# A change to a kernel

A Trainium2 kernel in raw Bass. Each change is traced through the code before it is run; then its result is given, and at the end why.

## The inputs

From the reference program:

~~~python
D_MODEL = 1024
BATCH = 1
SEQ = 256
DEPTH = 2
D_MIX = D_MODEL
CONV_W = D_MIX // 4
CONV_K = 31
POOL_W = D_MIX // 4
POOL_WINDOWS = (2, 4, 8, 16)
POOL_G = 4
POOL_GW = POOL_W // POOL_G
HEAD_DIM = 64
ATTN_W = D_MIX // 2
N_HEADS = ATTN_W // HEAD_DIM
IDX_HEADS = 4
IDX_DIM = 64
TOPK_MAX = 256
Q_BLOCK = 128
ROPE_THETA = 10000.0
PLE_DIM = 256
EPS = 1e-6
SPLITS = (CONV_W, CONV_W, CONV_W,
          POOL_W, POOL_W,
          ATTN_W, ATTN_W, ATTN_W, ATTN_W,
          IDX_HEADS * IDX_DIM, IDX_DIM, IDX_HEADS)
D_IN = 3 * CONV_W + 2 * POOL_W + 4 * ATTN_W + IDX_HEADS * IDX_DIM + IDX_DIM + IDX_HEADS
CTX_LEN = 256
GRID_W = 64
NEG_INF = -1e30
GLA_HEADS = 6
GLA_DK = 32
GLA_DV = 64
GLA_LOWRANK = 16
GLA_TAU = 16.0
GLA_CHUNK = 16
ROPE_BASE = 10000.0
SC_WIDTH = 256
SC_GROUPS = 4
NA_HEADS = 6
NA_DH = 64
NA_WIN_ROWS = 8
NA_WIN_COLS = 16
FFN_DIM = 2816
GLA_QK = GLA_HEADS * GLA_DK
GLA_V = GLA_HEADS * GLA_DV
NA_W = NA_HEADS * NA_DH
_drawn_inputs = setup_inputs
def setup_inputs(seed=0):
    out = dict(first_inputs(seed))
    for name, value in second_inputs(seed + 1).items():
        if name != "x":
            out[name + "_2"] = value
    return out
def setup_inputs(seed=0):
    import zlib
    import numpy as np
    out = dict(_drawn_inputs(seed))
    spreads = {}
    factors = {'conv_dw_b': 4.73,
     'conv_ln_b': 8.0,
     'conv_pw_b': 5.814,
     'pool_b': 6.271,
     'gla_wg2_fw_2': 2.916,
     'gla_bg_fw_2': 8.0,
     'gla_wg2_bw_2': 2.872,
     'gla_bg_bw_2': 8.0,
     'gla_norm_g_2': 6.386,
     'sc_conv_b_2': 8.0,
     'na_rpb_2': 64.0,
     'ffn_conv_b_2': 7.119,
     'norm_ffn_g_2': 2.962}
    for name, (base, spread) in spreads.items():
        noise = np.random.default_rng([zlib.crc32(name.encode()), seed]).standard_normal(out[name].shape)
        drawn = base * np.exp(spread * noise) if base else spread * noise
        out[name] = __import__('jax').numpy.asarray(drawn.astype(out[name].dtype))
    for name, factor in factors.items():
        out[name] = (out[name] * factor).astype(out[name].dtype)
    return out
~~~

## The kernel

This version passes the check below. Parts that the changes do not touch are left out, as marked.

~~~python
from contextlib import ExitStack
import numpy as np
import concourse.bass as bass
from concourse import mybir
F32 = mybir.dt.float32
F32R = mybir.dt.float32r
ALU = mybir.AluOpType
ACT = mybir.ActivationFunctionType
AX_X = mybir.AxisListType.X
P = 128
T = 256
TC = 512
TT = T // P
D = 1024
KS = D // P
DEPTH = 2
UNIT = 1024
# ... lines 18 to 28 left out
NATIVE_FROM = Z1["pin"]
# ... lines 30 to 32 left out
ROWS1 = (2, 5, 9, 12)
# ... lines 34 to 38 left out
GH, GDK, GDV = 6, 32, 64
# ... lines 40 to 42 left out
CH = 32
# ... lines 44 to 52 left out
def param_columns():
    cols, at = {}, 0
    def add(name, n):
        nonlocal at
        cols[name] = at
        at += n
# ... lines 59 to 63 left out
    for l in range(DEPTH):
        for name, n in (("nmix", KS), ("nffn", KS), ("bada", 48), ("glag", 1), ("scw", 6), ("scbias", 2),
                        ("fw", 3 * 2 * FT), ("fb", 2 * FT)):
            add(f"{name}{l}", n)
    add("fin2", KS)
    add("cvec", 2 * KS)
# ... lines 70 to 125 stand in the diff
def build(nc, ws, prm, cc, c1, c2, xt, ptin, mat1, wgp, nab, out):
    with ExitStack() as ctx:
        sems = {}
        def S(name):
            if name not in sems:
                sems[name] = ctx.enter_context(nc.semaphore(name))
            return sems[name]
        def sb(stack, name, shape, dt=F32):
            return stack.enter_context(nc.sbuf_tensor(name, shape, dt))
# ... lines 135 to 137 left out
        RAWB = sb(ctx, "RAWB", [P, RAW, UNIT])
        WHI = sb(ctx, "WHI", [P, SPL, UNIT], F32R)
        WLO = sb(ctx, "WLO", [P, SPL, UNIT], F32R)
        CST = sb(ctx, "CST", [P, NCC])
# ... lines 142 to 148 stand in the diff
            return CST[:, a:a + n]
        def prm_col(name, i=0, n=1):
            a = PC[name] + i
            return PRM[:, a:a + n]
# ... lines 153 to 218 left out
        bank = [ctx.enter_context(nc.psum_tensor(f"bank{i}", [P, 512], F32)) for i in range(8)]
# ... lines 220 to 227 left out
        def bl(ap, n):
            return ap.unsqueeze(2).broadcast_to([ap.shape[0], ap.shape[1], n])
# ... lines 230 to 259 left out
        def state(kind, j, h):
            if j == 2:
                at = 1536 + P * kind + GDV * (h - 4)
            else:
                at = (512 * j if kind < 2 else 1024 + T * j) + T * (kind % 2) + GDV * h
            return SZ[:, at:at + GDV]
# ... lines 266 to 272 stand in the diff
            def next_tile(self):
# ... lines 274 to 278 left out
        def ends_pair(it, uc=False):
# ... lines 280 to 283 left out
        def _(sp):
            for k in range(KS // 2):
# ... lines 286 to 297 stand in the diff
        @block.gpsimd
        def _(pool):
            me = Side(pool, "pool")
            pool.dma_start(CST[:], cc).then_inc(S("ld_cst"), 16)
            nc.gpsimd.memset(CV2[:], 0.0).then_inc(S("cv_zeroed"), 1)
# ... lines 303 to 351 left out
        def _(pe):
# ... lines 353 to 357 left out
            def unit():
                u = me.u
                me.u += 1
# ... lines 361 to 384 stand in the diff
                b = me.next_tile() if b is None else b
# ... lines 386 to 388 left out
                order = list(order or range(slabs))
                for i, s in enumerate(order):
# ... lines 391 to 399 left out
                    if i % 8 == 7 and i != slabs - 1:
                        ins.then_inc(S("unit_done"), 1)
                ins.then_inc(S("unit_done"), 1)
                read_by(b, freed)
# ... lines 404 to 410 stand in the diff
                    ins = nc.tensor.matmul(bank[b][:, 0:T], RAWB[:, u % RAW, s * P:(s + 1) * P], Y1[:, s, :],
                                           start=(s == 0), stop=(s == KS - 1))
                ins.then_inc(S("unit_done"), 1)
# ... lines 414 to 467 left out
                    ins = nc.tensor.matmul(bank[4][:, 0:n], cst("ones"), sq[:, s, 0:n], start=(s == 0), stop=(s == KS - 1))
# ... lines 469 to 477 left out
                    nc.tensor.matmul(bank[4][:, 0:n], cst("ones"), sq[:, k, 0:n], start=(k == 0), stop=False)
# ... lines 479 to 481 left out
                    ins = nc.tensor.matmul(bank[4][:, 0:n], cst("ones"), sq[:, last + k, 0:n], start=False, stop=(k == 1))
                ins.then_inc(S("ms_ready"), 1)
                read_by(4, "ms_eps")
            def attention(items, score, p, pt_bank, out, uc=False, between=None):
                n = len(items)
# ... lines 487 to 497 stand in the diff
# ... lines 498 to 508 left out
                                ins = nc.tensor.transpose(bank[b][:, c0 + k * P:c0 + (k + 1) * P], p[:, j % 3, e, k * P:(k + 1) * P], cst("ident"))
# ... lines 510 to 526 left out
            for l in range(DEPTH):
# ... lines 528 to 553 left out
                def index(i):
                    qt, h, b = i // IDXH, i % IDXH, 6 + i % 2
                    nk = P * (qt + 1)
                    if b in held:
                        pe.wait_ge(*held[b])
                    ins = nc.tensor.matmul(bank[b][:, 0:nk], Z[half(h), Z1["qi"] + h // 2, qt * P:(qt + 1) * P],
                                           Z[half(h), Z1["kiwi"], 0:nk], start=True, stop=True)
                    ins.then_inc(S("idx_ready"), 1)
                    read_by(b, "idx_freed")
# ... lines 563 to 638 left out
                        ins = nc.tensor.matmul(bank[b][:, 0:T], cst("ones256"), src[:, k, :], start=(k == 0), stop=(k == 1))
# ... lines 640 to 651 left out
                def ple():
                    hi, lo = unit()
                    for j in range(4):
# ... lines 655 to 662 left out
                        ins.then_inc(S("unit_done" if j == 3 else "ple_ready"), 1)
                        read_by(b, "ple_freed")
                for t in range(NZ1):
                    b = t % 4 if t < ATTEND_FROM - 1 else t % 2
                    if t < NATIVE_FROM:
# ... lines 668 to 678 stand in the diff
# ... lines 679 to 707 left out
            for l in range(DEPTH):
# ... lines 709 to 775 left out
                            ins = nc.tensor.transpose(bank[b][:, k * P:(k + 1) * P], KX[:, j, k * P:(k + 1) * P], cst("ident"))
# ... lines 777 to 809 left out
                def gated_tile(i):
                    pe.wait_ge(S("qd_ready"), me.nth("qd_ready"))
                    for j in range(3):
                        b = 4 if j == 2 else 2 * (i % 2) + j
                        if b in held:
                            pe.wait_ge(*held[b])
                        for c in range(NCH):
                            ins = nc.tensor.matmul(bank[b][key_rows(j, c), c * P:(c + 1) * P], keys(j, c, 2 * seqs)[:, i, :],
                                                   QD[:, i % 2, j, c * P:(c + 1) * P], start=True, stop=True)
                        ins.then_inc(S("a_ready"), 1)
                        read_by(b, "am_read")
# ... lines 821 to 863 left out
                            ins = nc.tensor.matmul(bank[4][:, 6 * i + 2 * k:6 * i + 2 * k + 2], OM[:, k, i * P:(i + 1) * P], cst("blk2"),
                                                   start=True, stop=True)
# ... lines 866 to 880 left out
                for i, name in enumerate(TILES2):
# ... lines 882 to 889 left out
                    if i == 15:
# ... lines 891 to 914 stand in the diff
                    if not uc:
# ... lines 916 to 923 left out
                def end_of_gated(i):
                    if i == 0:
# ... lines 926 to 931 stand in the diff
                    return nc.tensor.matmul(bk[:, 0:nk], ZB[half(e), Z2["nq"] + pr, o + qt * P:o + (qt + 1) * P],
                                            ZB[half(e), Z2["nk"] + pr, o:TC], start=True, stop=True)
                def pv2(j, it, bk):
                    pr, qt, nk, own = it
                    o, k0 = (T, 2) if own else (0, 0)
                    for kt in range(nk // P):
                        for e in range(2):
                            h = 2 * pr + e
                            ins = nc.tensor.matmul(bk[half(e), o + qt * P:o + (qt + 1) * P],
                                                   V2[:, k0 + kt, VW + h * 64:VW + (h + 1) * 64],
# ... lines 942 to 947 stand in the diff
                    stats_behind(m, n, SQ2)
                rows(5)
                fm_side_by_side(AHEAD, n, rhs, "up_freed", "x_split")
                columns(5)
# ... lines 952 to 960 stand in the diff
        @block.scalar
        def _(act):
            me = Side(act, "act")
            split = 0
            def A(out, in_, func=ACT.Copy, **kw):
# ... lines 966 to 992 stand in the diff
                    for c in range(n // T):
# ... lines 994 to 1001 stand in the diff
                A(ROWS[:], bank[b][:]).then_inc(S("rows_copied"), 1)
# ... lines 1003 to 1028 left out
            def softmax(items, lbuf, ptbuf, stb, scale, done, together, between=None):
# ... lines 1030 to 1052 left out
                for j in (n - 2, n - 1):
                    act.wait_ge(S("pv_done"), me.nth("pv_done"))
                    done(items[j])
# ... lines 1056 to 1073 stand in the diff
                for t in range(TT):
# ... lines 1075 to 1098 left out
                def silu(name, g0, n):
                    z = Z1[name]
                    act.wait_ge(S("z_freed"), zb + z + n)
                    for k in range(0, n, 2):
# ... lines 1103 to 1114 stand in the diff
                    if t == 5:
# ... lines 1116 to 1123 stand in the diff
                    if t == 8:
# ... lines 1125 to 1194 left out
                for m in range(KS + 2):
# ... lines 1196 to 1201 left out
                    if m >= 3 and m % 2 == 1:
# ... lines 1203 to 1210 stand in the diff
            act.wait_ge(S("pw_freed"), 2 * DEPTH)
            me.seen["z_freed"] = NZ1 * DEPTH
            for l in range(DEPTH):
                uc = l < DEPTH - 1
                n = TC if uc else T
                seqs = 2 if uc else 1
                if l == 0:
                    act.wait_ge(S("ld_ctx"), 16)
# ... lines 1219 to 1227 stand in the diff
                    for t in range(4):
# ... lines 1229 to 1287 left out
                for i in range(NFIRST, NZ2):
# ... lines 1289 to 1310 left out
                    if i == 13:
                        act.wait_ge(S("z_freed"), me.nth("z_freed", 13))
                        A(ZB[:, Z2["r"]:Z2["r"] + 3, 0:n], ZB[:, Z2["r"]:Z2["r"] + 3, 0:n], ACT.Silu).then_inc(S("rsilu_ready"), 1)
                    if i == 14:
                        for j in range(3):
                            act.wait_ge(S("kt_ready"), me.nth("kt_ready"))
                            for a, b in ((0, TC),) if uc else ((0, P), (T, TC)):
# ... lines 1318 to 1326 stand in the diff
                def end_of_gated(i):
# ... lines 1328 to 1341 left out
                        A(NHI[:, 5 + k, 0:n], OY[:, k, 0:n]).then_inc(S("xh_ready"), 1)
# ... lines 1343 to 1368 stand in the diff
                    if p >= 2:
# ... lines 1370 to 1375 left out
        def _(dve):
            me = Side(dve, "dve")
            V = nc.vector
# ... lines 1379 to 1404 stand in the diff
                    V.scalar_tensor_tensor(t, m, -0.5, g, ALU.mult, ALU.mult).then_inc(S("dve_chain"), 1)
# ... lines 1406 to 1408 left out
                    V.scalar_tensor_tensor(o, t, 1.5, g, ALU.add, ALU.mult).then_inc(S(last), 1)
                    dve.wait_ge(S(last), me.nth(last))
            def add_squares(m, n, sq):
# ... lines 1412 to 1417 left out
                V.tensor_tensor(sq[:, 0:2, 0:n], sq[:, 0:2, 0:n], sq[:, at:at + 2, 0:n], ALU.add).then_inc(S("sq_used"), 1)
# ... lines 1419 to 1421 left out
            def stats(n, ms):
                dve.wait_ge(S("ms_ready"), me.nth("ms_ready"))
                V.tensor_scalar(ms[:, 0, 0:n], bank[4][:, 0:n], EPS, None, ALU.add).then_inc(S("ms_eps"), 1)
                rsqrt(ms[:, 0, 0:n], ms[:, 2, 0:n], ms[:, 1, 0:n], ms[:, 3, 0:n])
            def split_lo(n, src, o, done, slabs=range(KS)):
# ... lines 1427 to 1438 stand in the diff
                for i in range(n + 1):
                    if i < n:
                        k, nk = i % 3, items[i][2]
                        if i >= 3:
# ... lines 1443 to 1449 stand in the diff
                        V.tensor_scalar(stb[:, k, 1, :], stb[:, k, 0, :], -scale, None, ALU.mult).then_inc(S("l_ready"), 1)
# ... lines 1451 to 1463 left out
# ... lines 1464 to 1479 stand in the diff
                rest(4)
# ... lines 1481 to 1494 left out
                def index(i):
                    qt, h = i // IDXH, i % IDXH
                    nk = P * (qt + 1)
                    dve.wait_ge(S("idx_freed"), me.nth("idx_freed"))
                    if h == 0:
                        ins = V.tensor_scalar(SC[:, qt, 0:nk], RL[:, i % 2, 0:nk], WI[:, qt, h:h + 1], None, ALU.mult)
                    else:
                        ins = V.scalar_tensor_tensor(SC[:, qt, 0:nk], RL[:, i % 2, 0:nk], WI[:, qt, h:h + 1],
                                                     SC[:, qt, 0:nk], ALU.mult, ALU.add)
                    ins.then_inc(S("rl_used"), 1)
                    dve.wait_ge(S("rl_used"), me.nth("rl_used"))
# ... lines 1506 to 1535 left out
                def attend(k):
# ... lines 1537 to 1558 left out
# ... lines 1559 to 1565 stand in the diff
# ... lines 1566 to 1572 left out
# ... lines 1573 to 1580 stand in the diff
# ... lines 1581 to 1641 left out
                for m in range(KS):
# ... lines 1643 to 1647 left out
                    V.tensor_tensor(X[:, m, 0:T], X[:, m, 0:T], PL[:, m, :], ALU.add).then_inc(S("x_new"), 1)
            stats(T, MS1)
# ... lines 1650 to 1661 stand in the diff
# ... lines 1662 to 1673 left out
            def residual(l, n, gate, units, sq):
                for m in range(KS):
                    rest(units)
                    add_squares(m, n, sq)
                    dve.wait_ge(S("unit_done"), me.u)
# ... lines 1679 to 1686 left out
            dve.wait_ge(S("x_new"), me.nth("x_new", KS * (DEPTH + 1)))
            for l in range(DEPTH):
                uc = l < DEPTH - 1
# ... lines 1690 to 1696 stand in the diff
# ... lines 1697 to 1700 left out
                def rope(t):
# ... lines 1702 to 1707 left out
                    V.tensor_tensor(z, z, AM[:, 0:T], ALU.add).then_inc(S("rope_done"), 1)
# ... lines 1709 to 1797 left out
                def masks(i):
                    def across(ap, n):
                        return ap.rearrange("p (c h t) -> p c h t", c=NCH, h=n)
                    def mask(name, n):
                        return c2v(name).rearrange("p (c t) -> p c t", c=NCH).unsqueeze(2).broadcast_to([P, NCH, n, CH])
                    four, two = AF[:, i, 0:512], AF[:, i, 512:768]
                    b = 2 * (i % 2)
                    dve.wait_ge(S("a_ready"), me.nth("a_ready"))
                    V.tensor_tensor(across(four, 4), across(bank[b][:], 4), mask("maskf", 4), ALU.mult).then_inc(S("am_read"), 1)
                    dve.wait_ge(S("a_ready"), me.nth("a_ready"))
                    V.tensor_tensor(across(AM[:], 4), across(bank[b + 1][:], 4), mask("maskb", 4), ALU.mult).then_inc(S("am_read"), 1)
                    dve.wait_ge(S("a_ready"), me.nth("a_ready"))
                    last = across(bank[4][:], 4)
                    V.tensor_tensor(across(two, 2), last[:, :, 0:2, :], mask("maskf", 2), ALU.mult)
                    V.tensor_tensor(across(OM[:, 2, 0:T], 2), last[:, :, 2:4, :], mask("maskb", 2), ALU.mult).then_inc(S("am_read"), 1)
                    dve.wait_ge(S("am_read"), me.nth("am_read", 3))
                    V.tensor_tensor(four, four, AM[:], ALU.add)
                    V.tensor_tensor(two, two, OM[:, 2, 0:T], ALU.add).then_inc(S("af_ready"), 1)
                    dve.wait_ge(S("af_ready"), me.nth("af_ready"))
# ... lines 1817 to 1868 left out
# ... lines 1869 to 1888 stand in the diff
# ... lines 1889 to 1912 left out
                softmax(items2(uc), bias2, L2, ST2, 1.0, False, end_of_gated)
                for k in range(3):
# ... lines 1915 to 1934 stand in the diff
                            j = w * FT + p
                            V.scalar_tensor_tensor(y[:, :, 1:], b[:, :, :-1], prm_col(f"fw{l}", j),
                                                   y[:, :, 1:], ALU.mult, ALU.add).then_inc(S("dve_chain"), 1)
                            dve.wait_ge(S("dve_chain"), me.nth("dve_chain"))
                            V.scalar_tensor_tensor(y[:, :, :-1], b[:, :, 1:], prm_col(f"fw{l}", 4 * FT + j),
                                                   y[:, :, :-1], ALU.mult, ALU.add).then_inc(S("up_freed"), 1)
# ... lines 1941 to 1963 left out
def tm_units(w):
    t = w.reshape(KS, P, -1).transpose(1, 0, 2)
    return [t[:, s:s + 2].reshape(P, -1) for s in range(0, KS, 2)]
# ... lines 1967 to 1980 left out
    q, k, v, lf, lb, r, sb_, sc_, sx, nq, nk, nv = o[:12]
# ... lines 1982 to 1996 left out
def constants():
    f = np.float32
    cc, c1, c2 = np.zeros((P, NCC), f), np.zeros((P, NC1), f), np.zeros((P, NC2), f)
    def put(arr, table, name, value):
        a, n = table[name]
        arr[:, a:a + n] = value
    i = np.arange(P)
    put(cc, CC, "ident", np.eye(P))
    put(cc, CC, "ones", 1.0 / D)
# ... lines 2006 to 2012 stand in the diff
            perm[d + 32, d] = -1.0
# ... lines 2014 to 2054 left out
def kernel(**inp):
# ... lines 2056 to 2059 left out
    ws = np.zeros((NU, P, UNIT), f)
    at = 0
    def put(units):
# ... lines 2063 to 2123 stand in the diff
        prm[:, PC[name]:PC[name] + vec.shape[1]] = vec
    for l in range(DEPTH):
# ... lines 2126 to 2155 left out
    cc, c1, c2 = constants()
# ... lines 2157 to 2164 left out
~~~

## The check

Each version is built for the chip and then run in the instruction-level simulator with its race detector on. The run must end, and the outputs must be finite and agree with the reference within bounds. A version can fail by a data race, a semaphore race, a deadlock, NaN or inf, wrong values, a read of memory that it has not written, or a refusal by the build. The simulator fills memory that was never written with NaN and refuses most reads of bytes that still belong to an earlier tile.

## Change 1, to the kernel above

~~~diff
--- before.py
+++ after.py
@@ -70,56 +70,61 @@
     return cols, at
 PC, NPC = param_columns()
 ROW_U = 4
-GATED_ROWS = ((5, 6, 7), (5, 6))
-UP_ROWS = 9
+ROW_TILES = 12
+BESIDE_ROWS = (5, 4)
+UP_GROUPS = (1, 4, 2)
+UP_ROWS = sum(UP_GROUPS)
+RAW, SPL, AHEAD = 4, 3, 2
 def up_half(l, m):
     return l == 0 and m % 2 == 0 and 4 <= m < 4 + 4 * UP_ROWS
-ROW_TILES = 12
-def unit_widths():
-    w, plain = [], []
-    def add(widths):
-        w.extend(widths)
-        plain.extend([False] * len(widths))
-    def rows(n):
-        w.extend([UNIT] * (n * ROW_U))
-        plain.extend([True] * (n * ROW_U))
-    def half_rows():
-        w.extend([UNIT] * 2)
-        plain.extend([True] * 2)
+def up_group(m):
+    tile = (m - 4) // 4
+    for n in UP_GROUPS:
+        if tile < n:
+            return tile, n
+        tile -= n
+def stream():
+    widths, native, rows_at = [], [], []
+    def add(ws, unsplit=False):
+        widths.extend(ws)
+        native.extend([unsplit] * len(ws))
+    def rows(units):
+        rows_at.extend([len(widths) + AHEAD] * units)
     for l in range(DEPTH):
-        rows(1 if l > 0 else 0)
+        rows(ROW_U if l > 0 else 0)
         add([UNIT] * 4)
         for t in range(NZ1):
-            w.append(UNIT)
-            plain.append(t >= NATIVE_FROM)
-            if t in ROWS1:
-                half_rows()
+            add([UNIT], t >= NATIVE_FROM)
+            rows(2 if l == 0 and t in ROWS1 else 0)
         add([UNIT] * (1 + KS + 1 + KS))
-    rows(1)
+    rows(ROW_U)
     for l in range(DEPTH):
-        rows(1)
+        rows(ROW_U)
         add([2 * VW] * 4 + [UNIT] * NFIRST + [2 * VW] * 4 + [UNIT] * (NZ2 - NFIRST))
-        rows(len(GATED_ROWS[l]))
+        rows(BESIDE_ROWS[l] * ROW_U)
         add([UNIT] * KS)
-        rows(1)
+        rows(ROW_U)
         for m in range(2 * FT):
             add([UNIT])
-            if up_half(l, m):
-                half_rows()
+            rows(2 if up_half(l, m) else 0)
         add([UNIT, UNIT, 6 * P] * KS)
-    return w, plain
-WIDTHS, PLAIN = unit_widths()
-NU = len(WIDTHS)
-SPLIT_UNITS = [u for u in range(NU) if not PLAIN[u]]
-SPLIT_NO = [sum(not p for p in PLAIN[:u]) for u in range(NU)]
-RAW, SPL, AHEAD = 4, 3, 2
+    order = []
+    for w in range(len(widths)):
+        order.extend([-1] * rows_at.count(w) + [w])
+    return widths, native, order
+WIDTHS, NATIVE, ORDER = stream()
+NW, NU = len(WIDTHS), len(ORDER)
+W_AT = [ORDER.index(w) for w in range(NW)]
+R_AT = [u for u in range(NU) if ORDER[u] < 0]
+SPLIT_W = [w for w in range(NW) if not NATIVE[w]]
+SPLIT_NO = [sum(not x for x in NATIVE[:w]) for w in range(NW)]
 def layout(names):
     out, at = {}, 0
     for name, n in names:
         out[name] = (at, n)
         at += n
     return out, at
-CC, NCC = layout([("ident", P), ("ones", P), ("ones256", P), ("blk", P), ("glrone", 1), ("sel", 2), ("qsc", 1), ("blk2", 2)])
+CC, NCC = layout([("ident", P), ("ones", P), ("ones256", P), ("blk", P), ("glrone", 1), ("sel", 10), ("qsc", 1), ("blk2", 2)])
 C1, NC1 = layout([("perm", P), ("cos", T), ("sin", T), ("causal", 2 * T), ("win0", 4 * T), ("win1", 4 * P)])
 C2, NC2 = layout([("perm", P), ("cos", T), ("sin", T), ("uf", T), ("ub", T), ("maskf", P), ("maskb", P),
                   ("bd4", T), ("bd2", P)])
@@ -142,7 +147,7 @@
         PRM = sb(ctx, "PRM", [P, NPC])
         MOD = sb(ctx, "MOD", [P, DEPTH, 48, 2])
         GM = sb(ctx, "GM", [P, KS, 2])
-        CV2 = sb(ctx, "CV2", [P, KS, 32])
+        CV2 = sb(ctx, "CV2", [P, KS, 40])
         ROWS = sb(ctx, "ROWS", [P, 512])
         def cst(name):
             a, n = CC[name]
@@ -266,7 +271,7 @@
         GATE_BANK, O_BANK = (7, 4, 5, 6), (6, 7, 5)
         class Side:
             def __init__(self, eng, name):
-                self.eng, self.name, self.seen, self.u, self.tile = eng, name, {}, 0, 0
+                self.eng, self.name, self.seen, self.u, self.r, self.tile = eng, name, {}, 0, 0, 0
             def nth(self, name, k=1):
                 self.seen[name] = self.seen.get(name, 0) + k
                 return self.seen[name]
@@ -286,12 +291,15 @@
                 sp.dma_start(X[:, 2 * k:2 * k + 2, 0:T], xt[:, 2 * k:2 * k + 2, 0:T]).then_inc(S(f"ld_x{k}"), 16)
             for u in range(NU):
                 if u >= RAW:
-                    if PLAIN[u - RAW]:
-                        sp.wait_ge(S("unit_done"), u - RAW + 1)
+                    w = ORDER[u - RAW]
+                    if w < 0:
+                        sp.wait_ge(S("row_done"), R_AT.index(u - RAW) + 1)
+                    elif NATIVE[w]:
+                        sp.wait_ge(S("unit_done"), w + 1)
                     else:
-                        sp.wait_ge(S("lo_ready"), SPLIT_NO[u - RAW] + 1)
-                w = WIDTHS[u]
-                sp.dma_start(RAWB[:, u % RAW, 0:w], ws[u, :, 0:w]).then_inc(S(f"raw{u % RAW}"), 16)
+                        sp.wait_ge(S("lo_ready"), SPLIT_NO[w] + 1)
+                n = UNIT if ORDER[u] < 0 else WIDTHS[ORDER[u]]
+                sp.dma_start(RAWB[:, u % RAW, 0:n], ws[u, :, 0:n]).then_inc(S(f"raw{u % RAW}"), 16)
             sp.wait_ge(S("x_new"), KS * (DEPTH + 2))
             sp.dma_start(out, X[:, :, 0:T]).then_inc(S("stored"), 16)
             sp.wait_ge(S("stored"), 16)
@@ -361,24 +369,25 @@
                 k = SPLIT_NO[u]
                 pe.wait_ge(S("lo_ready"), k + 1)
                 return WHI[:, k % SPL, :], WLO[:, k % SPL, :]
-            def rows(b, s0=0, s1=KS):
-                if s0 == 0 and b in held:
+            def rows(b, s0=0, s1=KS, at=0, tiles=1):
+                if s0 == 0 and at == 0 and b in held:
                     pe.wait_ge(*held[b])
                 for s in range(s0, s1):
-                    u = me.u
+                    u = R_AT[me.r]
                     if s % 2 == 0:
                         pe.wait_ge(S(f"raw{u % RAW}"), 16 * (u // RAW + 1))
                     g = 32 * (s % 4)
-                    ins = nc.tensor.matmul(bank[b][g:g + 32, :], CV2[:, s, :], RAWB[:, u % RAW, (s % 2) * 512:(s % 2 + 1) * 512],
-                                           start=(s < 4), stop=(s >= 4))
+                    ins = nc.tensor.matmul(bank[b][g:g + 32, :], CV2[:, s, 8 - 2 * at:40 - 2 * at],
+                                           RAWB[:, u % RAW, (s % 2) * 512:(s % 2 + 1) * 512],
+                                           start=(s < 4 and at == 0), stop=(s >= 4 and at == tiles - 1))
                     if s % 2 == 1:
-                        ins.then_inc(S("unit_done"), 1)
-                        me.u += 1
-            def columns(b):
+                        ins.then_inc(S("row_done"), 1)
+                        me.r += 1
+            def columns(b, tiles=1):
                 pe.wait_ge(S("rows_copied"), me.nth("rows_copied"))
                 for j in range(4):
-                    ins = nc.tensor.matmul(bank[b][:, 2 * j:2 * j + 2], ROWS[:, j * P:(j + 1) * P], cst("sel"),
-                                           start=True, stop=True)
+                    ins = nc.tensor.matmul(bank[b][:, 2 * tiles * j:2 * tiles * (j + 1)], ROWS[:, j * P:(j + 1) * P],
+                                           cst("sel")[:, 0:2 * tiles], start=True, stop=True)
                 ins.then_inc(S("cols_ready"), 1)
                 read_by(b, "mod_done")
             def fm(slabs, n, rhs, freed, given=None, given_from=0, order=None, b=None):
@@ -404,7 +413,7 @@
             def native(b, freed):
                 if b in held:
                     pe.wait_ge(*held[b])
-                u = me.u
+                u = W_AT[me.u]
                 me.u += 1
                 pe.wait_ge(S(f"raw{u % RAW}"), 16 * (u // RAW + 1))
                 for s in range(KS):
@@ -487,11 +496,11 @@
                 for i in range(n + 3):
                     if i < n:
                         for e in range(2):
-                            b = 2 * (i % 2) + e
+                            b = (2 * i + e) % 3
                             if b in held:
                                 pe.wait_ge(*held[b])
                         for e in range(2):
-                            b = 2 * (i % 2) + e
+                            b = (2 * i + e) % 3
                             ins = score(items[i], e, bank[b])
                             read_by(b, "s_freed")
                         ins.then_inc(S("s_ready"), 1)
@@ -668,11 +677,11 @@
                         fm(KS, T, x_lat, "z_freed", b=b)
                     else:
                         native(b, "z_freed")
-                    if t in ROWS1:
-                        i = ROWS1.index(t) % 2
-                        rows(5, 4 * i, 4 * i + 4)
-                    if t in (7, 14):
-                        columns(5)
+                    if l == 0 and t in ROWS1:
+                        i = ROWS1.index(t)
+                        rows(5, 4 * (i % 2), 4 * (i % 2) + 4, i // 2, 2)
+                    if l == 0 and t == 14:
+                        columns(5, 2)
                     if t == 5:
                         pe.wait_ge(S("ld_c1"), 16)
                         head_weights()
@@ -891,24 +900,8 @@
                         states()
                 pe.wait_ge(S("z_freed"), me.nth("z_freed", NZ2 - NFIRST))
                 pe.wait_ge(S("ek_ready"), me.nth("ek_ready"))
-                if uc:
-                    gated_tile(0)
-                    rows(5)
-                    gated_tile(1)
-                    columns(5)
-                    rows(6)
-                    gated_tile(2)
-                    columns(6)
-                    rows(7)
-                    gated_tile(3)
-                    columns(7)
-                else:
-                    gated_tile(0)
-                    rows(5)
-                    gated_tile(1)
-                    columns(5)
-                    rows(6)
-                    columns(6)
+                for i in range(2 * seqs):
+                    gated_tile(i)
                 pe.wait_ge(S("af_ready"), me.nth("af_ready", 2))
                 for pr in range(3):
                     ins = gated_latent(pr)
@@ -926,6 +919,8 @@
                         output_means()
                     if i == 1:
                         output_scales()
+                    if i >= 1 and i - 1 < 2 * BESIDE_ROWS[l]:
+                        rows(3, 4 * ((i - 1) % 2), 4 * ((i - 1) % 2) + 4, (i - 1) // 2, BESIDE_ROWS[l])
                 def score2(it, e, bk):
                     pr, qt, nk, own = it
                     o = T if own else 0
@@ -942,6 +937,7 @@
                                                    PT2[:, j % 2, e, kt * P:(kt + 1) * P], start=(kt == 0), stop=(kt == nk // P - 1))
                     return ins
                 attention(items2(uc), score2, L2, lambda e: (4 + e, 0), pv2, uc, end_of_gated)
+                columns(3, BESIDE_ROWS[l])
                 pe.wait_ge(S("y_split"), me.nth("y_split", 5))
                 for m in range(KS):
                     fm(KS, n, rhs, "wo_freed", "y_split" if m == 0 else None, 5)
@@ -952,9 +948,9 @@
                 for m in range(AHEAD, 2 * FT):
                     fm(KS, n, rhs, "up_freed")
                     if up_half(l, m):
-                        rows(5, 2 * (m % 4), 2 * (m % 4) + 4)
-                    if m % 4 == 3 and up_half(l, m - 1):
-                        columns(5)
+                        rows(5, 2 * (m % 4), 2 * (m % 4) + 4, *up_group(m))
+                    if m % 4 == 0 and up_half(l, m - 2) and up_group(m - 2)[0] == up_group(m - 2)[1] - 1:
+                        columns(5, up_group(m - 2)[1])
                 for m in range(KS):
                     fm(FT, n, lambda s: (HHI[:, s, 0:n], HLO[:, s, 0:n]), "wo_freed", "hid_split" if m == 0 else None)
                     stats_behind(m, n, SQF)
@@ -966,27 +962,22 @@
                 return nc.scalar.activation(out, in_, func, **kw)
             def split_to(n):
                 nonlocal split
-                while split < min(n, NU):
-                    u, k = split, SPLIT_NO[split]
+                while split < min(n, NW):
+                    u, k, w = W_AT[split], SPLIT_NO[split], WIDTHS[split]
                     split += 1
-                    if PLAIN[u]:
+                    if NATIVE[split - 1]:
                         continue
                     act.wait_ge(S(f"raw{u % RAW}"), 16 * (u // RAW + 1))
                     if k >= SPL:
-                        act.wait_ge(S("unit_done"), SPLIT_UNITS[k - SPL] + 1)
-                    w = WIDTHS[u]
+                        act.wait_ge(S("unit_done"), SPLIT_W[k - SPL] + 1)
                     A(WHI[:, k % SPL, 0:w], RAWB[:, u % RAW, 0:w]).then_inc(S("hi_ready"), 1)
-            def rest(n=1, rows=0):
+            def rest(n=1):
                 for _ in range(n):
-                    me.u += 1 + rows
+                    me.u += 1
                     split_to(me.u + AHEAD)
-            def plain(n):
-                me.u += n
-            def ahead():
-                split_to(me.u + AHEAD)
-            def unit(n=1, rows=0):
-                rest(n, rows)
-                act.wait_ge(S("unit_done"), me.u - rows)
+            def unit(n=1):
+                rest(n)
+                act.wait_ge(S("unit_done"), me.u)
             def shift_hi(l, n, shift):
                 for s in range(KS):
                     act.wait_ge(S("t_ready"), me.nth("t_ready"))
@@ -994,8 +985,9 @@
                         w = slice(c * T, (c + 1) * T)
                         ins = A(NHI[:, s, w], TB2[:, s, w], ACT.Identity, bias=MOD[:, l, shift + s, c:c + 1])
                     ins.then_inc(S("xh_ready"), 1)
-            def copy_rows(b, u):
-                act.wait_ge(S("unit_done"), u)
+            def copy_rows(b, tiles=1):
+                me.r += tiles * ROW_U
+                act.wait_ge(S("row_done"), me.r)
                 if made_rows[0] > 0:
                     act.wait_ge(S("cols_ready"), me.nth("cols_ready"))
                 made_rows[0] += 1
@@ -1056,18 +1048,16 @@
             act.dma_start(PRM[:], prm).then_inc(S("ld_prm"), 16)
             act.wait_ge(S("ld_prm"), 16)
             act.wait_ge(S("cv_zeroed"), 1)
-            A(CV2[:, :, 0:2], prm_col("cvec", 0, 2 * KS).rearrange("p (s c) -> p s c", c=2), ACT.Silu).then_inc(S("c_ready"), 1)
+            A(CV2[:, :, 8:10], prm_col("cvec", 0, 2 * KS).rearrange("p (s c) -> p s c", c=2), ACT.Silu).then_inc(S("c_ready"), 1)
             for l in range(DEPTH):
                 if l == 0:
                     for k in range(KS // 2):
                         act.wait_ge(S(f"ld_x{k}"), 16)
                         squares(T, Y1, 2 * k, 2 * k)
-                    ahead()
+                    split_to(AHEAD)
                 guess(MS1[:, 0, :], MS1[:, 2, :], "ms_eps")
                 if l > 0:
-                    plain(ROW_U)
-                    copy_rows(5, me.u)
-                    ahead()
+                    copy_rows(5)
                 zb = NZ1 * l
                 split_hi(T, Y1, 0, "t_ready")
                 unit(4)
@@ -1103,12 +1093,9 @@
                         ins = A(GT1[:, g0 + k:g0 + k + 2, :], Z[:, z + k:z + k + 2, :], ACT.Silu)
                     ins.then_inc(S("silu_ready"), 1)
                 for t in range(NZ1):
-                    half_rows = 2 if t in ROWS1 else 0
-                    unit(1, half_rows)
+                    unit()
                     A(Z[:, t, :], bank[t % 4 if t < ATTEND_FROM - 1 else t % 2][:, 0:T], ACT.Identity,
                       bias=prm_col(f"bin{l}", t)).then_inc(S("z_freed"), 1)
-                    if t in ROWS1[1::2]:
-                        rows_u = me.u
                     if t == 3:
                         act.wait_ge(S("z_freed"), zb + 4)
                         A(SG[:], Z[:, Z1["glu"]:Z1["glu"] + 2, :], ACT.Sigmoid).then_inc(S("glu_ready"), 1)
@@ -1116,8 +1103,8 @@
                         for qt in range(TT):
                             act.wait_ge(S("wi_ready"), me.nth("wi_ready"))
                             A(WI[:, qt, :], bank[6 + qt][:, 64:64 + IDXH]).then_inc(S("wi_freed"), 1)
-                    if t in (6, 13):
-                        copy_rows(5, rows_u)
+                    if l == 0 and t == 13:
+                        copy_rows(5, 2)
                     if t == 7:
                         act.wait_ge(S("ki_roped"), l + 1)
                         A(Z[64:P, Z1["kiwi"], :], Z[0:64, Z1["kiwi"], :]).then_inc(S("ki_ready"), 1)
@@ -1203,8 +1190,7 @@
                         squares(T, Y1, m - 3, m - 3)
                 summed[0] += 1
             guess(MS1[:, 0, :], MS1[:, 2, :], "ms_eps")
-            plain(ROW_U)
-            copy_rows(5, me.u)
+            copy_rows(5)
             act.wait_ge(S("x_new"), me.nth("x_new", KS))
             act.wait_ge(S("x_split"), me.nth("x_split", KS * DEPTH))
             act.wait_ge(S("y_split"), me.nth("y_split", KS * DEPTH))
@@ -1219,9 +1205,7 @@
                 if l == 0:
                     stats(TC, SQ2)
                 guess(MS2[:, 0, :], MS2[:, 2, :], "ms_eps")
-                plain(ROW_U)
-                copy_rows(7, me.u)
-                ahead()
+                copy_rows(7)
                 shift_hi(l, TC, SH1)
                 act.wait_ge(S("x_split"), me.nth("x_split", KS))
                 def values(v):
@@ -1318,9 +1302,6 @@
                                 ins = A(OM[:, j, a:b], bank[4 + j][:, a:b])
                             ins.then_inc(S("kt_copied"), 1)
                 act.wait_ge(S("z_freed"), me.nth("z_freed", NZ2 - 13))
-                for b in GATED_ROWS[l]:
-                    plain(ROW_U)
-                    copy_rows(b, me.u)
                 for k in range(3):
                     act.wait_ge(S("gpv_done"), me.nth("gpv_done"))
                     A(OM[:, k, 0:n], bank[O_BANK[k]][:, 0:n], ACT.Square).then_inc(S("osq_ready"), 1)
@@ -1343,26 +1324,24 @@
                 if l == 0:
                     act.wait_ge(S("o_freed"), me.nth("o_freed", 2 * DEPTH))
                 softmax(items2(uc), L2, PT2, ST2, 1.0, done2, False, end_of_gated)
-                ahead()
+                copy_rows(3, BESIDE_ROWS[l])
                 act.wait_ge(S("y_split"), me.nth("y_split", KS))
                 residual(n, 1, SQ2)
                 guess(MS2[:, 0, 0:n], MS2[:, 2, 0:n], "ms_eps")
-                plain(ROW_U)
-                copy_rows(5, me.u)
-                ahead()
+                copy_rows(5)
                 shift_hi(l, n, SH2)
                 act.wait_ge(S("x_split"), me.nth("x_split", KS))
                 for p in range(FT + 2):
                     if p < FT:
                         for w in range(2):
-                            unit(1, 2 if up_half(l, 2 * p + w) else 0)
+                            unit()
                             j = w * FT + p
                             if w == 0 and p >= 3:
                                 act.wait_ge(S("hid_split"), me.nth("hid_split"))
                             A(CF[:, w, p % 3, 0:n], bank[me.next_tile()][:, 0:n], ACT.Identity,
                               bias=prm_col(f"fb{l}", j), scale=prm_col(f"fw{l}", 2 * FT + j)).then_inc(S("centre_ready"), 1)
-                        if p % 2 == 1 and up_half(l, 2 * p):
-                            copy_rows(5, me.u - 1)
+                        if p % 2 == 1 and up_half(l, 2 * p) and up_group(2 * p)[0] == up_group(2 * p)[1] - 1:
+                            copy_rows(5, up_group(2 * p)[1])
                     if 1 <= p < FT + 1:
                         act.wait_ge(S("up_freed"), me.nth("up_freed", 2))
                         A(CF[:, 0, (p - 1) % 3, 0:n], CF[:, 0, (p - 1) % 3, 0:n], ACT.Silu).then_inc(S("fsilu_ready"), 1)
@@ -1379,26 +1358,21 @@
             split = 0
             def split_to(n):
                 nonlocal split
-                while split < min(n, NU):
-                    u, k = split, SPLIT_NO[split]
+                while split < min(n, NW):
+                    u, k, w = W_AT[split], SPLIT_NO[split], WIDTHS[split]
                     split += 1
-                    if PLAIN[u]:
+                    if NATIVE[split - 1]:
                         continue
                     dve.wait_ge(S("hi_ready"), k + 1)
-                    w = WIDTHS[u]
                     V.tensor_tensor(WLO[:, k % SPL, 0:w], RAWB[:, u % RAW, 0:w], WHI[:, k % SPL, 0:w].bitcast(F32),
                                     ALU.subtract).then_inc(S("lo_ready"), 1)
-            def rest(n=1, rows=0):
+            def rest(n=1):
                 for _ in range(n):
-                    me.u += 1 + rows
+                    me.u += 1
                     split_to(me.u + AHEAD)
-            def plain(n):
-                me.u += n
-            def ahead():
-                split_to(me.u + AHEAD)
-            def unit(n=1, rows=0):
-                rest(n, rows)
-                dve.wait_ge(S("unit_done"), me.u - rows)
+            def unit(n=1):
+                rest(n)
+                dve.wait_ge(S("unit_done"), me.u)
             def rsqrt(m, g, t, out, done="dve_chain"):
                 dve.wait_ge(S("rs_guess"), me.nth("rs_guess"))
                 for o, last in ((g, "dve_chain"), (out, done)):
@@ -1427,12 +1401,15 @@
                 for s in slabs:
                     dve.wait_ge(S("xh_ready"), me.nth("xh_ready"))
                     V.tensor_tensor(NLO[:, s, o:o + n], src[:, s, 0:n], NHI[:, s, o:o + n].bitcast(F32), ALU.subtract).then_inc(S(done), 1)
-            def modulation(b):
+            def modulation(b, tiles=1):
                 l, first = taken[0] // ROW_TILES, 4 * (taken[0] % ROW_TILES)
-                taken[0] += 1
+                taken[0] += tiles
                 dve.wait_ge(S("cols_ready"), me.nth("cols_ready"))
-                V.tensor_tensor(MOD[:, l, first:first + 4, :], bank[b][:, 0:8].rearrange("p (j c) -> p j c", c=2),
-                                bl(prm_col(f"bada{l}", first, 4), 2), ALU.add).then_inc(S("mod_done"), 1)
+                for i in range(tiles):
+                    at = slice(first + 4 * i, first + 4 * i + 4)
+                    made = bank[b][:, 0:8 * tiles].rearrange("p (j r c) -> p j r c", j=4, c=2)[:, :, i, :]
+                    ins = V.tensor_tensor(MOD[:, l, at, :], made, bl(prm_col(f"bada{l}", at.start, 4), 2), ALU.add)
+                ins.then_inc(S("mod_done"), 1)
             taken = [0]
             def softmax(items, bias, lbuf, stb, scale, together, between=None):
                 n = len(items)
@@ -1443,7 +1420,7 @@
                             dve.wait_ge(S("pt_ready"), me.nth("pt_ready", 1 if together else 2))
                         dve.wait_ge(S("s_ready"), me.nth("s_ready"))
                         for e in range(2):
-                            V.tensor_tensor_reduce(out=lbuf[:, k, e, 0:nk], in0=bank[2 * (i % 2) + e][:, 0:nk], in1=bias(items[i], e),
+                            V.tensor_tensor_reduce(out=lbuf[:, k, e, 0:nk], in0=bank[(2 * i + e) % 3][:, 0:nk], in1=bias(items[i], e),
                                                    scale=1.0, scalar=-3.0e38, op0=ALU.add, op1=ALU.max,
                                                    accum_out=stb[:, k, 0, e:e + 1]).then_inc(S("s_freed"), 1)
                         dve.wait_ge(S("s_freed"), me.nth("s_freed", 2))
@@ -1464,16 +1441,13 @@
             dve.wait_ge(S("dve_chain"), me.nth("dve_chain"))
             for l in range(DEPTH):
                 if l == 0:
-                    ahead()
+                    split_to(AHEAD)
                     me.nth("sq_ready", KS // 2)
                 stats(T, MS1)
                 for s in range(KS):
                     V.scalar_tensor_tensor(Y1[:, s, :], X[:, s, 0:T], prm_col(f"norm{l}", s), MS1[:, 3, :],
                                            ALU.mult, ALU.mult).then_inc(S("t_ready"), 1)
                 zb = NZ1 * l
-                if l > 0:
-                    plain(ROW_U)
-                    ahead()
                 split_lo(T, Y1, 0, "x_split")
                 if l > 0:
                     modulation(5)
@@ -1559,7 +1533,7 @@
                     if k in TAPS_AFTER:
                         taps(*TAPS_AFTER[k])
                 for t in range(NZ1):
-                    rest(1, 2 if t in ROWS1 else 0)
+                    rest()
                     if t == 4:
                         dve.wait_ge(S("glu_ready"), l + 1)
                         dve.wait_ge(S("z_freed"), zb + 2)
@@ -1573,8 +1547,8 @@
                     if t == 8:
                         dve.wait_ge(S("z_freed"), zb + Z1["qi"] + 2)
                         rope(1, "qi_roped")
-                    if t in (8, 15):
-                        modulation(5)
+                    if l == 0 and t == 15:
+                        modulation(5, 2)
                     if t == 10:
                         dve.wait_ge(S("wi_freed"), TT * (l + 1))
                         dve.wait_ge(S("ple_hi"), l + 1)
@@ -1650,12 +1624,10 @@
             for s in range(KS):
                 V.scalar_tensor_tensor(X[:, s, 0:T], X[:, s, 0:T], prm_col("fin1", s), MS1[:, 3, :],
                                        ALU.mult, ALU.mult).then_inc(S("x_new"), 1)
-            plain(ROW_U)
             def modulate(l, n, gain, shift, scale):
                 V.scalar_tensor_tensor(GM[:], MOD[:, l, scale:scale + KS, :], 1.0, bl(prm_col(gain, 0, KS), 2),
                                        ALU.add, ALU.mult).then_inc(S("dve_chain"), 1)
                 dve.wait_ge(S("dve_chain"), me.nth("dve_chain"))
-                ahead()
                 for s in range(KS + 1):
                     for c in range(n // T):
                         w = slice(c * T, (c + 1) * T)
@@ -1690,7 +1662,6 @@
                 n = TC if uc else T
                 seqs = 2 if uc else 1
                 nt = 2 * seqs
-                plain(ROW_U)
                 if uc:
                     modulation(5)
                     me.nth("sq_ready", KS // 2)
@@ -1869,20 +1840,8 @@
                 me.tile += NZ2
                 dve.wait_ge(S("z_freed"), me.nth("z_freed", NZ2 - 10))
                 dve.wait_ge(S("rsilu_ready"), me.nth("rsilu_ready"))
-                plain(len(GATED_ROWS[l]) * ROW_U)
-                if uc:
-                    masks(0)
-                    masks(1)
-                    modulation(5)
-                    masks(2)
-                    modulation(6)
-                    masks(3)
-                    modulation(7)
-                else:
-                    masks(0)
-                    masks(1)
-                    modulation(5)
-                    modulation(6)
+                for i in range(nt):
+                    masks(i)
                 for k in range(3):
                     output(k)
                 def end_of_gated(i):
@@ -1915,20 +1874,19 @@
                     dve.wait_ge(S("xh_ready"), me.nth("xh_ready"))
                     V.tensor_tensor(NLO[:, 5 + k, 0:n], OY[:, k, 0:n], NHI[:, 5 + k, 0:n].bitcast(F32),
                                     ALU.subtract).then_inc(S("y_split"), 1)
-                ahead()
+                modulation(3, BESIDE_ROWS[l])
                 residual(l, n, G1, 1, SQ2)
                 dve.wait_ge(S("wo_freed"), me.nth("wo_freed", KS))
                 stats(n, MS2)
-                plain(ROW_U)
                 modulate(l, n, f"nffn{l}", SH2, SC2)
                 for p in range(FT + 2):
                     if p == 2:
                         modulation(5)
-                    if p % 2 == 0 and up_half(l, 2 * p - 2):
-                        modulation(5)
+                    if p % 2 == 1 and up_half(l, 2 * p - 4) and up_group(2 * p - 4)[0] == up_group(2 * p - 4)[1] - 1:
+                        modulation(5, up_group(2 * p - 4)[1])
                     if p < FT:
                         for w in range(2):
-                            unit(1, 2 if up_half(l, 2 * p + w) else 0)
+                            unit()
                             dve.wait_ge(S("centre_ready"), me.nth("centre_ready"))
                             b = seq(bank[me.next_tile()][:, 0:n], n)
                             y = seq(CF[:, w, p % 3, 0:n], n)
@@ -2006,7 +1964,7 @@
     put(cc, CC, "ones256", 1.0 / CONV_W)
     put(cc, CC, "blk", (i[:, None] // 64 == i[None, :] // 64) / 64.0)
     put(cc, CC, "glrone", ((i == 16) | (i == 48))[:, None])
-    put(cc, CC, "sel", i[:, None] % 32 == np.arange(2)[None, :])
+    put(cc, CC, "sel", i[:, None] % 32 == np.arange(10)[None, :])
     perm = np.zeros((P, P))
     for d in range(P):
         if d % 64 < 32:
@@ -2063,61 +2021,41 @@
         nonlocal at
         for u in units:
             assert u.shape[1] == WIDTHS[at]
-            ws[at, :, 0:u.shape[1]] = u
+            ws[W_AT[at], :, 0:u.shape[1]] = u
             at += 1
     def tiles(w, n=None):
         for m in range((w.shape[1] if n is None else n) // P):
             put(fm_units(w, m * P + np.arange(P)))
-    taken = 0
-    def rows(n):
-        nonlocal taken
-        for _ in range(n):
-            l, c = taken // ROW_TILES, taken % ROW_TILES * 512
-            put(tm_units(a["w_ada_2"][l][:, c:c + 512]))
-            taken += 1
-    halves = []
-    def half_rows():
-        nonlocal taken
-        if not halves:
-            l, c = taken // ROW_TILES, taken % ROW_TILES * 512
-            halves.extend(tm_units(a["w_ada_2"][l][:, c:c + 512]))
-            taken += 1
-        put([halves.pop(0), halves.pop(0)])
+    for i in range(DEPTH * ROW_TILES):
+        l, c = i // ROW_TILES, i % ROW_TILES * 512
+        for k, u in enumerate(tm_units(a["w_ada_2"][l][:, c:c + 512])):
+            ws[R_AT[i * ROW_U + k]] = u
     cols, v = columns1()
     v1 = v
     for l in range(DEPTH):
         w = a["w_in"][l]
-        rows(1 if l > 0 else 0)
         put(tm_units(w[:, v:v + 512]))
         for t, c in enumerate(cols):
             put(fm_units(w, c))
-            if t in ROWS1:
-                half_rows()
         pw = a["ple_w"][l].reshape(2, P, KS, P).transpose(1, 2, 0, 3)
         put([pw[:, 0:4].reshape(P, -1)])
         tiles(a["w_out"][l])
         put([pw[:, 4:8].reshape(P, -1)])
         tiles(a["ple_gate_w"][l])
-    rows(1)
     cols2, v, nv = columns2()
     for l in range(DEPTH):
         w = a["w_in_2"][l]
-        rows(1)
         put(tm_units(w[:, v:v + VW]))
         for c in cols2[:NFIRST]:
             put(fm_units(w, c))
         put(tm_units(w[:, nv:nv + VW]))
         for c in cols2[NFIRST:]:
             put(fm_units(w, c))
-        rows(len(GATED_ROWS[l]))
         tiles(a["w_out_2"][l])
-        rows(1)
         for m in range(2 * FT):
             put(fm_units(a["ffn_w_up_2"][l], m % 2 * FFN + m // 2 * P + np.arange(P)))
-            if up_half(l, m):
-                half_rows()
         tiles(a["ffn_w_down_2"][l])
-    assert at == NU
+    assert at == NW and len(R_AT) == DEPTH * ROW_TILES * ROW_U
     prm = np.zeros((P, NPC), f)
     def par(name, vec):
         vec = vec.reshape(-1, P).T
~~~

### Trace

1. Inventory, in diff order.
   - Stream: `stream()` builds `ORDER`, with row units two weights later (`AHEAD`). `GATED_ROWS` gives way to `BESIDE_ROWS = (5, 4)`, and `UP_GROUPS = (1, 4, 2)` is added. `sel` grows to 10 columns.
   - `CV2` becomes [P, KS, 40]. `Side` gets `r`.
   - SP: a ring slot is freed by `row_done`, `unit_done` or `lo_ready`.
   - `native` uses `W_AT`.
   - `attention` scores use banks `(2 * i + e) % 3`. Part 1's half-tile rows (`ROWS1`) run only for l == 0, with one `columns(5, 2)` at t == 14.
   - Gated rows leave banks 5, 6, 7 and go to bank 3 in `end_of_gated`, then `columns(3, ...)`. Up-projection rows stay in bank 5, with `columns` moved from `m % 4 == 3` to `m % 4 == 0`.
   - ACT and DVE: `plain`/`ahead` removed, `copy_rows` and `modulation` grouped, softmax banks changed. Host: `ws` is filled through `W_AT` and `R_AT`.

2. Does the row count match? Part 1: four half tiles at l = 0 make 2, plus 1 at l = 1, plus 1 after the loop, giving 4. Part 2, l = 0: 1 + 5 + 1 + 7 = 14. Part 2, l = 1: 1 + 4 + 1 = 6. The total is 24, or 96 units, so `len(R_AT) == DEPTH * ROW_TILES * ROW_U` holds.

3. Can a modulation group cross a layer, or be late? The groups are tiles 0-1, 2, 3, 4, 5-9, 10, 11, 12-15, 16-17, 18, 19-22, 23. The boundary at 12 falls between groups, so `first + 4 * i` stays at or below 44. The groups of 4 and 2 finish during layer 0's up-projection, before layer 1 reads its first tiles.

4. Are the grouped rows placed properly? The vector sits in `CV2[:, :, 8:10]`; the window `8 - 2 * at:40 - 2 * at` is 32 wide and puts it at output rows 2·at and 2·at+1. For at = 4 the window is 0:32, with rows 8 and 9. `sel` has ones at i % 32 = 0..9 to match. The memset covers the other columns and `cv_zeroed` orders it before the Silu. `modulation` reads (j r c) with 8·tiles columns, matching `2 * tiles * j`. The index arithmetic agrees.

5. Accumulation flags for one group: at = 0 with s < 4 starts each of the four 32-partition quadrants, and everything later accumulates. The Trainium skill's PSUM page says `first_mm` clears the bank's bits in the quadrants written. Nothing else may therefore start a matmul in that bank until the group ends; this is tested in step 9.

6. Could the ring deadlock? In the up loop, rows after weight m stand before weight m+3. Around m = 6 and m = 8, in local numbers, the order is W7 W8 R R W9 W10 R R W11. W9 reuses W7's slot and W10 reuses W8's, both freed by `lo_ready`. The first R after W10 reuses the first R of m = 6, freed by `row_done`. ACT at m splits only W(m+2), which precedes the rows of m. For the 20 units beside attention, the next two weights are already split and neither splitter asks for a third until `residual`. No cycle shows.

7. Attention banks: i = 0 uses 0 and 1, i = 1 uses 2 and 0, i = 2 uses 1 and 2. Each score waits `held[b]`, filled by `read_by(b, "s_freed")`; DVE reads `bank[(2 * i + e) % 3]` in that same order. At i = 1, bank 0 waits for the e = 0 read of item 0. Bank 3 is left alone by the scores. `rows(3, ...)` first waits `held[3]`, left by the masks. The call site of `between` is left out. Layer 1's last half needs i = 8, which `range(n + 3)` reaches if n is 6.

8. Part 1 keeps bank 5 open from t = 2 to t = 14. Its other users there stand in left-out lines, so nothing is concluded from it.

9. Up loop, l = 0. `up_half` is true for m = 4, 6, ..., 30. m = 4 and 6 belong to group (0, 1), m = 8..22 to the group of 4, and m = 24..30 to the group of 2.
   - m = 4: `rows(5, 0, 4, 0, 1)` waits `held[5]`, the `mod_done` of tile 10.
   - m = 6: `rows(5, 4, 8, 0, 1)` closes tile 11 in bank 5.
   - m = 8: `up_half(l, 8)` is true, so `rows(5, 0, 4, 0, 4)` is issued first. Only below it does `m % 4 == 0 and up_half(l, m - 2)` issue `columns(5, 1)`.
   Question: what holds the m = 8 rows until ACT has copied tile 11 out of bank 5? The wait for `rows_copied` is inside `columns`, which now follows. `held[5]` is still tile 10's `mod_done`, since `read_by(5, "mod_done")` is only in `columns`. Previously, `columns(5)` ran at m = 7, before these rows.

10. Does another wait order it? ACT's `copy_rows(5, 1)` comes at p = 3, after m = 7's centre copy. Fm m = 8 needs the split of W8, which ACT made inside `unit()` for m = 6, earlier than the copy. Its output bank is released by `up_freed` of an earlier tile, a DVE read that does not follow this ACT copy. Step 6 shows that the row slots depend on `row_done` and `lo_ready` of W8 at latest. ACT's signal after the copy is `rows_copied`, which PE reads too late. Hence ACT's read of bank 5 and PE's writes of bank 5 are unordered: same bytes, all four quadrants. The PSUM page names two engines on one bank and quadrant as a collision.

11. The consequences continue. `columns(5, 1)` at m = 8 then writes columns 0:8 of bank 5 with `start=True`, over the new group's first half. It clears the bits, so the m = 10 rows (`start=False`) overwrite partial sums instead of adding. Those rows also skip `held`, because s0 = 4, while DVE's `modulation(5, 1)` for tile 11 reads bank 5 at p = 5: a second unordered pair. At m = 24 the same order of calls repeats, so the last tile of the group of 4 is exposed. At m = 32 no rows are issued, so that `columns` is harmless.

12. Ranking: no build refusal or cycle was found. The first fault is the unordered PE write of bank 5 at m = 8 against ACT's row copy, in layer 0 of part 2. The race does not depend on the schedule's luck, since no semaphore path joins the two. Wrong modulation values for layer 1 would follow. The forecast is a data race report on bank 5.

Verdict before the run: it fails with a data race (chance of passing: 4 in 100).

### Result

The version failed with a data race.

~~~text
PsumBankConflict: PSUM bank conflict (core 0): PE WRITE(bank5) and the earlier Activation READ(bank5) both use PSUM bank 5, partitions 0-31, and nothing orders them: the earlier instruction is Activation instruction #602 and engine PE is only synchronized with Activation instructions through #598.
Prior Instruction I-11260 : ACT Activation wait:S[cols_ready]>=6 out=[dt.float32@ROWS_set:[[512, 128], [1, 512]]] in=[dt.float32@bank5_set:[[512, 128], [1, 512]], 0, 1, 0] func=ActivationFunctionType.Copy  update:S[rows_copied]++1
Current Instruction I-5297 :  PE Matmult wait:S[raw0]>=768 out=[dt.float32@bank5_set:[[512, 32], [1, 512]]] in=[dt.float32@RAWB_set:[[4096, 128], [1, 512]], dt.float32@CV2_set+8:[[320, 128], [1, 32]]] start_tensor_calc=True stop_tensor_calc=False tile_size=(128, 32) tile_position=(0, 0) 
~~~

## Trying a fix

Steps 9 and 10 found this: Activation #602, waiting cols_ready>=6, copies tile 11 from bank 5 while PE's m = 8 start matmul writes it; PE is synchronized only through #598. Columns must precede rows, and modulation must move to p = 4, or PE and DVE deadlock.

~~~diff
--- before.py
+++ after.py
@@ -948,8 +948,8 @@
                 for m in range(AHEAD, 2 * FT):
                     fm(KS, n, rhs, "up_freed")
+                    if m % 4 == 0 and up_half(l, m - 2) and up_group(m - 2)[0] == up_group(m - 2)[1] - 1:
+                        columns(5, up_group(m - 2)[1])
                     if up_half(l, m):
                         rows(5, 2 * (m % 4), 2 * (m % 4) + 4, *up_group(m))
-                    if m % 4 == 0 and up_half(l, m - 2) and up_group(m - 2)[0] == up_group(m - 2)[1] - 1:
-                        columns(5, up_group(m - 2)[1])
                 for m in range(KS):
                     fm(FT, n, lambda s: (HHI[:, s, 0:n], HLO[:, s, 0:n]), "wo_freed", "hid_split" if m == 0 else None)
@@ -1883,6 +1883,6 @@
                     if p == 2:
                         modulation(5)
-                    if p % 2 == 1 and up_half(l, 2 * p - 4) and up_group(2 * p - 4)[0] == up_group(2 * p - 4)[1] - 1:
-                        modulation(5, up_group(2 * p - 4)[1])
+                    if p % 2 == 0 and up_half(l, 2 * p - 2) and up_group(2 * p - 2)[0] == up_group(2 * p - 2)[1] - 1:
+                        modulation(5, up_group(2 * p - 2)[1])
                     if p < FT:
                         for w in range(2):
~~~

At m = 8 and 24, columns waits rows_copied and refreshes held[5]; the next group's rows then wait mod_done. DVE gives it at p = 4 and 12, before it needs m = 9 or 25, so no cycle remains: W8 and W24 are already split, and ACT's copy comes at p = 3 and 11. The group ending at m = 30 closes at m = 32. Layer 1's grouped rows and left-out users of banks 3 and 5 remain the risk. Chance of passing: 85 in 100.

The patched version passed the check.

The pass confirms the two moves together; neither hunk was tested alone, and the patched version was not run on a chip. It cures the fault, since PE's rows now follow the copy and the modulation of the group before. The change's grouping stays. The later place of `modulation` is taken back, to the p it had before the change, while `columns` stays at `m % 4 == 0`. No other printed place needs the mend.

## Why change 1 failed

The quadrants of a bank that hold a finished group must be read out before the next group's matmuls write the same columns of them. The Trainium skill's PSUM page gives the ground: two engines on one bank and quadrant need ordering. Before the change, `columns(5)` at m = 7 supplied that wait ahead of the m = 8 rows. On a chip, the write could replace data not yet copied, and an overlap raises a collision.

The trace in hindsight. The forecast was right, by the true cause: step 9 decided it, and step 10 closed the other paths.

Step 11 is too narrow in one detail and false in another. It says of m = 24 that "the last tile of the group of 4 is exposed". All four tiles of that group lie in bank 5 until the single `copy_rows` copies the whole bank, and the m = 24 rows write all four quadrants, so all four tiles are exposed. The false one is "the m = 10 rows (`start=False`) overwrite partial sums instead of adding". The last of the four `columns` matmuls leaves the bits of columns 6:8 set, so there the rows add to the `columns` result; the overwrite holds for the other 510 columns. This comes from the code and the PSUM page, not from a run. Step 12 names only layer 1's values: tile 11, whose copy races first, belongs to layer 0, since `ROW_TILES` is 12, so layer 0's modulation is exposed too.

The second pair of step 11, `modulation(5, 1)` at p = 5, and the repeat at m = 24 were not reported, since the run ended earlier. The patched version has neither: `columns` comes first, and the next group's first rows wait for the `mod_done` of the group before.

Steps 7 and 8 rested partly on left-out lines. The pass of the patched version settles their doubts in the simulator only.

To carry over. When accumulation groups follow one another in one PSUM bank and the call that waits for a group's drain is moved, check that the wait for the drain, and the update of the bank's held record, still come before the next group's first matmul in the same quadrants of that bank. Then check that the reader which frees the bank does not itself wait for work behind that matmul. Check each group's end, not only the first.
